# A change to a kernel

A Trainium2 kernel in raw Bass. Each change is traced through the code before it is run; then its result is given, and at the end why.

## The inputs

From the reference program:

~~~python
D_MODEL = 2048
BATCH = 1
SEQ = 256
DEPTH = 1
NUM_MIXERS = 2
N_GLA_LAYERS = (DEPTH + NUM_MIXERS - 1) // NUM_MIXERS
N_GDN_LAYERS = DEPTH // NUM_MIXERS
EPS = 1e-6
CHUNK = 64
PLE_DIM = 256
D_FF = ((8 * D_MODEL + 3 * 256 - 1) // (3 * 256)) * 256
GLA_HEADS = 4
GLA_DK = D_MODEL // (2 * GLA_HEADS)
GLA_DV = D_MODEL // GLA_HEADS
GLA_KEY_DIM = GLA_HEADS * GLA_DK
GLA_VAL_DIM = GLA_HEADS * GLA_DV
GLA_GATE_RANK = 16
GLA_GATE_NORM = 16.0
GLA_PROJ = 2 * GLA_KEY_DIM + 2 * GLA_VAL_DIM + 2 * GLA_GATE_RANK
GDN_QK_HEADS = D_MODEL // 128
GDN_V_HEADS = 2 * GDN_QK_HEADS
GDN_DK = 128
GDN_DV = 128
GDN_KEY_DIM = GDN_QK_HEADS * GDN_DK
GDN_VAL_DIM = GDN_V_HEADS * GDN_DV
GDN_CONV_DIM = 2 * GDN_KEY_DIM + GDN_VAL_DIM
CONV_W = 5
GDN_PROJ = GDN_CONV_DIM + GDN_VAL_DIM + 4 * GDN_V_HEADS
MLSTM_HEADS = 8
MLSTM_WIDTH = D_MODEL
MLSTM_HEAD_DIM = MLSTM_WIDTH // MLSTM_HEADS
QK_CONV_WIDTH = 4
POOL_GROUPS = 4
POOL_WIDTH = D_MODEL // 2
POOL_WINDOWS = (2, 4, 8, 16)
def setup_inputs(seed=0):
    out = dict(first_inputs(seed))
    for name, value in second_inputs(seed + 1).items():
        if name != "x":
            out[name + "_2"] = value
    return out
def setup_inputs(seed=0):
    import zlib
    import numpy as np
    out = dict(_drawn_inputs(seed))
    spreads = {}
    factors = {'ple_norm': 5.636, 'mlstm_i_bias_2': 64.0, 'qk_conv_b_2': 8.0, 'mlstm_norm_w_2': 3.043}
    for name, (base, spread) in spreads.items():
        noise = np.random.default_rng([zlib.crc32(name.encode()), seed]).standard_normal(out[name].shape)
        drawn = base * np.exp(spread * noise) if base else spread * noise
        out[name] = jnp.asarray(drawn.astype(out[name].dtype))
    for name, factor in factors.items():
        out[name] = (out[name] * factor).astype(out[name].dtype)
    return out
~~~

## The kernel

This version passes the check below. Parts that the changes do not touch are left out, as marked.

~~~python
from contextlib import ExitStack
import concourse.bass as bass
from concourse import mybir
F32 = mybir.dt.float32
F32R = mybir.dt.float32r
BF16 = mybir.dt.bfloat16
I8 = mybir.dt.int8
ACT = mybir.ActivationFunctionType
ALU = mybir.AluOpType
AX = mybir.AxisListType
P = 128
T = 256
D = 2048
EPS = 1e-6
DFF = 5632
HF = 256
NC = 512
RAW_SLOTS = 8
HL_SLOTS = 4
LAG = 3
# ... lines 21 to 26 stand in the diff
TOTALS = T - 4
KF, QB, QF, KB = range(4)
MH, MD = 8, 256
VW = 258
POOL_WINDOWS = (2, 4, 8, 16)
GAIN_ROWS = 16
VEC = {"mixer_norm": (0, GAIN_ROWS)}
_at = GAIN_ROWS
for _name, _rows in (("gla_out_norm", 4), ("ffn_norm", 16), ("ple_norm", 16),
                     ("final_norm", 16), ("norm_pre", 16), ("pool_scale", 8), ("mlstm_norm", 16)):
    VEC[_name] = (_at, _rows)
    _at += _rows
VEC_ROWS = _at
class Job:
    def __init__(self, name, n, granules, width=NC, per_granule=1):
# ... lines 42 to 45 left out
def plan():
    full = granules(16)
    jobs = [
        Job("lr", 1, granules(16, 16), 2 * RANK), Job("qk", 4, full), Job("v", 4, full), Job("og", 4, full),
        Job("wo", 4, full),
        Job("f1", 12, full, NC, 2), Job("f1o", 4, granules(24)),
        Job("f2", 10, full, NC, 2), Job("f2o", 4, granules(20)),
# ... lines 53 to 55 left out
        Job("oz", 8, full, NC, 2), Job("gb", 4, full), Job("ga", 4, full),
# ... lines 57 to 68 left out
    for name, n, split in (
            ("x", 4, 1), ("lr0", 1, 0), ("lr", 1, 0), ("qk", 4, 0), ("vec", 1, 0), ("o", 4, 0), ("y", 4, 1),
# ... lines 71 to 78 left out
def build(nc, x, p, mixer_norm, gla_w_in, gla_w_gate_up, gla_b_gate, gla_out_norm, gla_w_out,
# ... lines 80 to 83 left out
    JOBS, J = plan()
# ... lines 85 to 88 left out
    qkv_at = 5 * D + 2 * MH
    SRC = {
        "lr": (gin, lambda n: 2 * GK + 2 * D), "qk": (gin, lambda n: n * NC),
        "v": (gin, lambda n: 2 * GK + n * NC), "og": (gin, lambda n: 2 * GK + D + n * NC),
        "wo": (rows(gla_w_out), lambda n: n * NC),
        "f1": (fin, lambda n: n * HF), "f1o": (fout[:, 0:24, :], lambda n: n * NC),
        "f2": (fin, lambda n: (n + 12) * HF), "f2o": (fout[:, 24:44, :], lambda n: n * NC),
        "pp": (rows(ple_w_proj), lambda n: n * NC), "pg": (rows(ple_w_gate), lambda n: n * NC),
        "ub": (win, lambda n: qkv_at + n * NC), "zb": (win, lambda n: qkv_at + 1024 + n * NC),
        "pool": None,
        "if": (win, lambda n: 5 * D), "qk2": (win, lambda n: n * NC),
        "v2": (win, lambda n: 2 * D + n * NC), "oz": (win, lambda n: 3 * D + n * MD),
        "gb": (win, lambda n: qkv_at + 2048 + D + n * NC), "ga": (win, lambda n: qkv_at + 2048 + n * NC),
        "pb": (rows(w_pool), lambda n: n * NC), "pm": (rows(w_mlstm), lambda n: n * NC),
        "out": (rows(w_out2), lambda n: n * NC),
    }
    SECOND_HALF = {"f1": DFF, "f2": DFF, "oz": D}
    ctx = ExitStack()
    with ctx:
        base = (nc.sbuf_base + 63) // 64 * 64
        used_to = [base]
        def at(name, shape, dt, offset):
            return nc.alloc_sbuf_tensor_at(name, shape, dt, offset=offset)
        def own(name, shape, dt, size):
            offset = used_to[0]
# ... lines 114 to 120 stand in the diff
        xb_hi, xb_at = own("xb_hi", [P, 16, T], F32R, 16384)
        xb_lo, _ = own("xb_lo", [P, 16, T], F32R, 16384)
        H, h_at = own("H", [P, 2, D], F32, 16384)
        ident, _ = own("ident", [P, P], F32, 512)
        vec, _ = own("vec", [P, VEC_ROWS], F32, 4 * VEC_ROWS)
        cbias, _ = own("cbias", [P, 32], F32, 128)
        cw, _ = own("cw", [P, P], F32, 512)
        ssq, _ = own("ssq", [P, 6, 2, 4], F32, 192)
        msq, _ = own("msq", [P, 8, 2], F32, 64)
        rstd, _ = own("rstd", [P, 8, 2], F32, 64)
        S2 = 6
        half, _ = own("half", [P, 16], F32, 64)
        hss, _ = own("hss", [P, 16], F32, 64)
        hms, _ = own("hms", [P, 16], F32, 64)
        hrs, _ = own("hrs", [P, 16], F32, 64)
        junk, _ = own("junk", [P, NC], BF16, 1024)
        ov = used_to[0]
        room = nc.sbuf_usable_end - ov
        V = at("V", [P, 2, D], F32, xb_at)
        low = at("low", [P, 2 * GH, 2 * T], F32, xb_at)
        G = at("G", [P, GH, 2, 2, T], F32, xb_at + 16384)
        vec_raw = at("vec_raw", [P, 3, P], F32, h_at)
        gain_raw = at("gain_raw", [GAIN_ROWS, P], F32, xb_at + 16384)
        junk2 = at("junk2", [P, NC], F32, xb_at)
        o = ov
        stage = at("stage", [P, 2, NC], F32, o); o += 4096
        gates_at = o
        gates = at("gates", [P, 2, NC], F32, o); o += 4096
        phase = o
        qkT = at("qkT", [P, 16, T], F32, o); o += 16384
        A_T = at("A_T", [P, 2, 4, P], F32, o); o += 4096
# ... lines 152 to 172 stand in the diff
        small = o + 8192
        o += 16384
        U = at("U", [P, 2, 1024], F32, o)
        ZB = at("ZB", [P, 2, 1024], F32, o + 8192)
        VA = at("VA", [P, 2, MH, VW], F32, o)
        GA = at("GA", [P, 2, D], F32, o); o += 2 * MH * VW * 4
        yb_hi = at("yb_hi", [P, 8, T], F32R, o)
        npw_bc = at("npw_bc", [P, D], F32, o); o += 8192
        yb_lo = at("yb_lo", [P, 8, T], F32R, o); o += 8192
        W = at("W", [P, 384], F32, o); o += 1536
        PT = at("PT", [P, 384], F32, o); o += 1536
        aR = at("aR", [MH, T], F32, o); o += 1024
# ... lines 185 to 203 left out
        OUT = at("OUT", [P, 2, D], F32, xb_at)
        acc = [[ctx.enter_context(nc.psum_tensor(f"acc{a}{b}", [P, NC], F32)) for b in range(2)]
               for a in range(2)]
        tp = [ctx.enter_context(nc.psum_tensor(f"tp{b}", [P, NC], F32)) for b in range(2)]
        mx = [ctx.enter_context(nc.psum_tensor(f"mx{b}", [P, NC], F32)) for b in range(2)]
        def sem(name):
            return ctx.enter_context(nc.semaphore(name))
        landed = [sem(f"landed{i}") for i in range(RAW_SLOTS)]
        hi_ready, lo_ready, consumed = sem("hi_ready"), sem("lo_ready"), sem("consumed")
        evac = [sem("evac0"), sem("evac1")]
        tp_ready = sem("tp_ready")
        tp_read = [sem("tp_read0"), sem("tp_read1")]
        xt_hi = sem("xt_hi")
        ms_ready, rstd_ready, squared = sem("ms_ready"), sem("rstd_ready"), sem("squared")
        loads = {k: sem(f"load_{k}") for k in (
            "ident", "gain", "vec", "masks", "diag", "wgu", "xagain", "p", "fn", "windows", "gbias",
            "npw", "out")}
        x_landed = [sem(f"x_landed{i}") for i in range(4)]
        act_self, dve_self = sem("act_self"), sem("dve_self")
# ... lines 223 to 228 stand in the diff
        tree_ready, decay_ready, totals_ready = sem("tree_ready"), sem("decay_ready"), sem("totals_ready")
        xq_ready, xk_ready, x_ready = sem("xq_ready"), sem("xk_ready"), sem("x_ready")
        keys_ready = sem("keys_ready")
        p_ready, a_ready = sem("p_ready"), sem("a_ready")
        ho_ms, ho_rstd = sem("ho_ms"), sem("ho_rstd")
        f_gate = sem("f_gate")
        sgp_ready, h_ready = sem("sgp_ready"), sem("h_ready")
        hf_ready = [sem("hf_ready0"), sem("hf_ready1")]
        s2_ready = sem("s2_ready")
        abs_ready, ln_ready, logf_ready, scan_ready, em_ready = (
            sem("abs_ready"), sem("ln_ready"), sem("logf_ready"), sem("scan_ready"), sem("em_ready"))
        qk2_ready = sem("qk2_ready")
        oz_sg, oz_prod = sem("oz_sg"), sem("oz_prod")
        s_ready, w_ready, wexp_ready, wmask_ready, pt_ready = (
            sem("s_ready"), sem("w_ready"), sem("wexp_ready"), sem("wmask_ready"), sem("pt_ready"))
        ya_ready = [sem("ya_ready0"), sem("ya_ready1")]
        merged_ready = [sem("merged_ready0"), sem("merged_ready1")]
        x2_ready, y_ready = sem("x2_ready"), sem("y_ready")
# ... lines 247 to 251 left out
        def cols(n, size=NC):
            return slice(n * size, (n + 1) * size) if isinstance(n, int) else bass.ds(n * size, size)
# ... lines 254 to 270 left out
        DEST = {"x": (xa_hi, xa_lo), "y": (xb_hi, xb_lo), "wo": (xa_hi, xa_lo), "f2o": (xb_hi, xb_lo),
                "pg": (xa_hi, xa_lo), "ub": (xb_hi, xb_lo), "ya": (xb_hi, xb_lo), "pm": (xa_hi, xa_lo),
                "pool": (yb_hi, yb_lo), "pt": (pT_hi, pT_lo), "f1": (hid_hi, hid_lo), "f2": (hid_hi, hid_lo)}
        def xt_part(job, part, k):
            src = {"f1o": "f1", "f2o": "f2", "lr": "x", "qk": "x", "v": "x", "og": "x", "wo": "y", "f1": "wo", "f2": "wo",
# ... lines 276 to 293 left out
        def block_totals(h, i, odd):
            if i == 0:
                per_block = G[:, h, :, :, :].rearrange("p z c t -> p (z c) t")
            else:
                per_block = totals[:, 4 * h:4 * h + 4, total_at(i):total_at(i) + (T >> i)]
# ... lines 299 to 315 left out
        def after_head(name, n):
            if (name, n) == ("og", 1):
                return GH - 1
# ... lines 319 to 327 left out
        SQ = {"x": 0, "gla": 4, "wo": 4 + 2 * GH, "f2o": 12 + 2 * GH, "pg": 20 + 2 * GH,
              "mlstm": 36 + 2 * GH, "out": 36 + 2 * GH + 2 * MH}
        X_BANKS = [acc[0][0], acc[0][1], mx[0], mx[1], acc[1][0], acc[1][1], tp[0], tp[1]]
        @block.sync
        def _(sp):
            sp.dma_start(ident[:, :], c_ident).then_inc(loads["ident"], 16)
            for n in range(4):
                sp.dma_start(H[:, :, cols(n)], x[0, :, cols(n)].rearrange("(t p) d -> p t d", p=P)) \
                    .then_inc(x_landed[n], 16)
            def load(job, n, j, ns):
# ... lines 338 to 340 left out
                if not (isinstance(g, int) and g < RAW_SLOTS):
                    sp.wait_ge(lo_ready, g - RAW_SLOTS + 1)
                dst = raw[:, slot, 0:kc * job.w].rearrange("p (k n) -> p k n", k=kc)
                if job.name == "pool":
                    sp.dma_start(dst, pool_w[0, n, k0 * P:(k0 + 1) * P, :].rearrange("(k p) c -> p k c", p=P)) \
                        .then_inc(landed[slot], 16)
                    return
                src, first = SRC[job.name]
                if job.dmas == 2:
                    for a in range(2):
                        c = first(n) + a * SECOND_HALF[job.name]
                        sp.dma_start(dst[:, :, a * HF:(a + 1) * HF],
                                     src[:, k0:k0 + kc, bass.ds(c, HF)]).then_inc(landed[slot], 16)
                else:
                    sp.dma_start(dst, src[:, k0:k0 + kc, bass.ds(first(n), job.w)]) \
# ... lines 356 to 364 stand in the diff
                    sp.dma_start(diag2[:, :], c_diag).then_inc(loads["diag"], 16)
                if j == 7:
                    sp.wait_ge(squared, SQ["x"] + 4)
                    sp.wait_ge(squared_too, 4)
                    sp.wait_ge(x_turned, 8)
                    sp.dma_start(vec_raw[:, 0, :], conv_w[0].rearrange("w (f p) -> (w f) p", p=P)) \
                        .then_inc(loads["vec"], 16)
                    at_row = GAIN_ROWS
                    for ap in (gla_out_norm, ffn_norm, ple_norm, final_norm, norm_pre, pool_scale, mlstm_norm):
                        flat = ap if len(ap.shape) == 1 else ap[0]
                        n = flat.shape[0] // P
                        sp.dma_start(vec_raw[at_row:at_row + n, 1, :], flat.rearrange("(f p) -> f p", p=P)) \
                            .then_inc(loads["vec"], 16)
                        at_row += n
                    sp.dma_start(vec_raw[0:32, 2, :], conv_b[0].rearrange("(f p) -> f p", p=P)) \
                        .then_inc(loads["vec"], 16)
            for job in JOBS:
                if job.name in LOOPED:
                    for j in range(job.G):
                        load(job, 0, j, 0)
                    with sp.Fori(0, loop_passes(job)) as i:
# ... lines 386 to 390 left out
                else:
                    for n in range(job.n):
                        for j in range(job.G):
                            load(job, n, j, n)
                            if (job.name, n) == ("qk", 0):
                                constants_after(j)
            for n in range(4):
                for t in range(2):
                    sp.wait_ge(y_ready, 2 * n + t + 1)
                    sp.dma_start(out[0, t * P:(t + 1) * P, cols(n)], OUT[:, t, cols(n)]) \
                        .then_inc(loads["out"], 16)
            sp.wait_ge(loads["out"], 16 * 8)
# ... lines 403 to 409 stand in the diff
                nc.gpsimd.tensor_tensor(rstd[:, i, :], msq[:, i, :], half[:, 0:2], ALU.pow) \
                    .then_inc(rstd_ready, 1)
            def head_root(h):
                pool.wait_ge(ho_ms, h + 1)
                nc.gpsimd.tensor_tensor(hrs[:, 2 * h:2 * h + 2], hms[:, 2 * h:2 * h + 2], half[:, 0:2],
                                        ALU.pow).then_inc(ho_rstd, 1)
            inverse_root(0)
            for h in range(GH):
                head_root(h)
            inverse_root(1)
            inverse_root(2)
            for n in range(4):
# ... lines 422 to 428 left out
            pool.wait_ge(tp_ready, 2 * (J["pg"].r0 + 4))
# ... lines 430 to 443 left out
            pool.wait_ge(ho_ms, GH + 1)
# ... lines 445 to 447 left out
        def _(act):
            def split_hi(job, n, j, ns):
# ... lines 450 to 452 left out
                slot, hl = sg % RAW_SLOTS, sg % HL_SLOTS
                visit = n if job.name in LOOPED else (n * job.G + j) // RAW_SLOTS
                act.wait_ge(landed[slot], visit * (16 * job.dmas) + job.landed0[slot] + 16 * job.dmas)
                if not (isinstance(g, int) and g < HL_SLOTS):
                    act.wait_ge(consumed, g - HL_SLOTS + 1)
                nc.scalar.copy(w_hi[:, hl, 0:kc * job.w], raw[:, slot, 0:kc * job.w]).then_inc(hi_ready, 1)
            def xt_high(name, n, k_of, scale, full):
                r = J[name].r0 + n
                hi = DEST[name][0]
                for b in range(2):
                    act.wait_ge(tp_ready, 2 * r + b + 1)
                    k = k_of(b)
                    if scale is None:
                        ins = nc.scalar.copy(hi[:, bass.ds(k, full), :],
# ... lines 467 to 477 left out
            def evacuate(job, n, ns):
# ... lines 479 to 483 left out
                if name == "lr":
                    nc.scalar.copy(stage[0:2 * RANK, 0, 0:P], a[0][0:2 * RANK, 0:P]).then_inc(evac[0], 1)
                elif name in ("qk", "v", "qk2", "v2", "ub", "pp"):
                    w = job.w
                    scale = None if name == "pp" else rstd[:, 0 if name in ("qk", "v") else S2, 0:1]
                    dst = {"qk": stage, "qk2": stage, "v": V, "v2": VA, "ub": U, "pp": PPJ}[name]
                    src = a[0][:, 0:w]
                    if name in ("qk", "qk2"):
                        act.wait_ge(tp_ready, stage_free(job, n))
# ... lines 493 to 503 left out
                    if scale is None:
                        nc.scalar.copy(dst, src).then_inc(evac[0], 1)
# ... lines 506 to 550 left out
            def evacuate_transposed(job, n):
                name = job.name
                if name == "qk":
                    act.wait_ge(tp_ready, 2 * (job.r0 + n) + 1)
                    nc.scalar.activation(qkT[:, 4 * n:4 * n + 2, :],
                                         tp[0][:, :].rearrange("p (k t) -> p k t", k=2), ACT.Copy,
                                         scale=GDK ** -0.5 if n < 2 else 1.0).then_inc(tp_read[0], 1)
                elif name == "og":
                    for b in range(2):
                        act.wait_ge(tp_read[b], J["vec"].r0 + 1)
# ... lines 561 to 569 left out
            def qk2_silu(n):
                for b in range(2):
                    act.wait_ge(tp_read[b], J["qk2"].r0 + n + 1)
# ... lines 573 to 580 left out
            def decays(h):
                act.wait_ge(tree_ready, h // 2 + 1)
                own = G[:, h, :, :, :].rearrange("p z c t -> p (z c t)")
                nc.scalar.activation(own, own, ACT.Exp, scale=1.0 / GATE_NORM).then_inc(decay_ready, 1)
            def total_decays(h):
                act.wait_ge(tree_ready, 2 + len(LEVELS) - 2)
                own = totals[:, 4 * h:4 * h + 4, :].rearrange("p q b -> p (q b)")
                nc.scalar.activation(own, own, ACT.Exp, scale=1.0 / GATE_NORM).then_inc(totals_ready, 1)
            def gla_keys(h):
                if h:
                    act.wait_ge(p_ready, score(h, -1))
                else:
                    for b in range(2):
                        act.wait_ge(tp_read[b], J["qk"].r0 + 4)
                for a in (KF, KB):
                    ins = nc.scalar.copy(X[:, a, :, :], qkT[:, 8 + 2 * h:10 + 2 * h, :])
                ins.then_inc(xk_ready, 1)
            def gla_merge(h, i):
                act.wait_ge(x_ready, h * len(LEVELS) + i)
                for a, odd in ((KF, 0), (KB, 1)):
                    blocks = [ap.rearrange("p c (b two l) -> p c b two l", two=2, l=LEVELS[i])[:, :, :, odd, :]
                              for ap in (keys[:, :, :], X[:, a, :, :])]
                    ins = nc.scalar.copy(blocks[0], blocks[1])
                ins.then_inc(keys_ready, 1)
            def gla_squares(h):
                for t in range(2):
                    act.wait_ge(tp_ready, 2 * (J["o"].r0 + h) + t + 1)
                    squares(SQ["gla"] + 2 * h + t, hss[:, 2 * h + t:2 * h + t + 1], tp[t][:, :])
            def mlstm_squares(h):
                for t in range(2):
                    act.wait_ge(tp_read[t], J["num"].r0 + h + 1)
                    squares(SQ["mlstm"] + 2 * h + t, hss[:, 2 * h + t:2 * h + t + 1], VA[:, t, h, 0:MD])
            def after_split(job, n, j, ns):
# ... lines 614 to 616 left out
                if name == "qk" and n == 0 and j < 4:
                    squares(SQ["x"] + j, ssq[:, 0, 0, j:j + 1], H[:, 0, cols(j)])
                if name == "qk" and n == 2:
                    gk_exp_of(j)
                if name == "qk" and n == 3:
# ... lines 622 to 626 left out
                if name == "v" and n == 1 and j < GH - 1:
# ... lines 628 to 653 left out
                if pj is not None and pj.name == "pg" and j == 6:
                    for t in range(2):
                        act.wait_ge(hf_ready[t], pn + 1)
                        squares(SQ["pg"] + 4 * pn + 2 + t, ssq[:, 4, t, pn:pn + 1], H[:, t, cols(pn)])
                if name == "f2o" and n == 1 and j == JV(job, "") - 1:
                    xt_high("pt", 0, lambda b: b, None, 1)
                if pj is not None and j == JV(job, pj.name):
                    evacuate_transposed(pj, pn)
                if name == "qk" and n == 0 and j == 5:
                    act.wait_ge(rstd_ready, 1)
                    act.wait_ge(tp_ready, 2 * J["lr0"].r0 + 1)
                    nc.scalar.activation(stage[:, 0, P:P + 2 * RANK], tp[0][:, 0:2 * RANK], ACT.Copy,
                                         scale=rstd[:, 0, 0:1]).then_inc(tp_read[0], 1)
# ... lines 667 to 675 stand in the diff
                    act.wait_ge(act_self, 1)
                    nc.scalar.activation(lnf[:, :, :], lnf[:, :, :], ACT.Ln, bias=1.0).then_inc(ln_ready, 1)
                if name == "qk2" and n == 1 and j == 3:
                    act.wait_ge(scan_ready, 1)
                    nc.scalar.activation(emR[:, :], mR[:, :], ACT.Exp, scale=-1.0).then_inc(em_ready, 1)
                if name == "og" and n == 1 and j == LAG + 2:
                    act.wait_ge(p_ready, GH * (SCORES + 1))
                    act.wait_ge(xq_ready, GH)
                    act.wait_ge(xk_ready, GH)
                    act.dma_start(xagain[:, :, :], x[0].rearrange("(t p) d -> p t d", p=P)) \
                        .then_inc(loads["xagain"], 16)
                if name == "f2o" and n == 0 and j == job.G - 1:
                    for t in range(2):
                        act.wait_ge(evac[t], E(J["f2"], 9))
                    act.dma_start(p_tok[:, :, :], p[0, 0].rearrange("(t p) d -> p t d", p=P)) \
                        .then_inc(loads["p"], 16)
                if name == "pp" and n == 1:
                    act.wait_ge(consumed, done(J["f2o"], 3))
                    act.dma_start(fn_bc[:, :], final_norm.rearrange("(a d) -> a d", a=1)
                                  .broadcast_to([P, D])).then_inc(loads["fn"], 16)
                if name == "ub" and n == 0 and j == 7:
                    act.wait_ge(sgp_ready, 4)
                    act.dma_start(windows[:, :, :], c_windows.rearrange("p (g t) -> p g t", g=4)) \
                        .then_inc(loads["windows"], 16)
                    act.dma_start(gate_bias[:, 0:MH], i_bias.broadcast_to([P, MH])) \
                        .then_inc(loads["gbias"], 16)
                    act.dma_start(gate_bias[:, MH:2 * MH], f_bias.broadcast_to([P, MH])) \
                        .then_inc(loads["gbias"], 16)
                if name == "pm" and n == 0 and j == 0:
                    act.wait_ge(consumed, done(J["pb"], 3))
                    act.dma_start(npw_bc[:, :], norm_post.broadcast_to([P, D])).then_inc(loads["npw"], 16)
            act.dma_start(gain_raw[:, :], mixer_norm[0].rearrange("(f p) -> f p", p=P)).then_inc(loads["gain"], 16)
            act.wait_ge(gain_ready, 1)
            for i in range(8):
# ... lines 710 to 714 left out
                if i == 4:
                    split_hi(J["lr"], 0, 0, 0)
            for job in JOBS:
                def column_tile(n, ns):
                    for j in range(job.G):
                        if job.name != "lr":
# ... lines 721 to 733 left out
        def _(pe):
            def product(job, n, j, ns):
                g = gran(job, n, j)
                k0, kc = job.gr[j]
                hl = (job.g0 + ns * job.G + j) % HL_SLOTS
# ... lines 739 to 743 left out
                if ns == 0:
                    for r, b in needs(job, j):
                        pe.wait_ge(tp_read[b], r + 1)
                pe.wait_ge(lo_ready, g + 1)
                for kk in range(kc):
                    k = k0 + kk
                    if job.name == "lr" and k % 2 == 0:
                        pe.wait_ge(x_split, k // 2 + 1)
                    kx = 2 * n + k if job.name == "pool" else k
                    hi = w_hi[:, hl, kk * w:(kk + 1) * w]
# ... lines 754 to 756 left out
                    if job.name in ("lr", "if"):
# ... lines 758 to 772 left out
            def bank(r, b):
                if not isinstance(r, int) or r > 0:
                    pe.wait_ge(tp_read[b], r)
            def transpose_round(r, src_of, per_bank=2):
                for b in range(2):
# ... lines 778 to 782 left out
                    ins.then_inc(tp_ready, 1)
            def transposes(job, n):
                name = job.name
                if name not in ("lr", "qk", "og", "qk2", "pm", "wo", "f2o", "pg", "f1", "f2", "pool", "ub", "if"):
# ... lines 787 to 795 left out
                if name in ("lr", "if"):
                    r, w = J[name + "0"].r0, job.w
                    for t in range(2):
                        bank(r, t)
                        nc.tensor.transpose(tp[t][:, 0:w], stage[0:w, t, 0:P], ident[0:w, 0:w]) \
                            .then_inc(tp_ready, 1)
                elif name in ("qk", "qk2", "pm"):
                    transpose_round(r, lambda f, t: stage[:, t, f * P:(f + 1) * P])
                elif name in ("og", "wo", "f2o", "pg"):
                    transpose_round(r, lambda f, t: H[:, t, n * NC + f * P:n * NC + (f + 1) * P])
                elif name in ("f1", "f2", "pool"):
                    transpose_round(r, lambda f, t: stage[:, t, f * P:(f + 1) * P], 1)
                elif name == "ub":
                    pe.wait_ge(loads["windows"], 16)
                    for b in range(2):
# ... lines 811 to 818 left out
                        ins.then_inc(tp_ready, 1)
            def vectors():
                r = J["vec"].r0
                pe.wait_ge(loads["vec"], 16 * 9)
                bank(r, 0)
                nc.tensor.transpose(tp[0][:, 0:P], vec_raw[:, 0, :], ident[:, :])
                nc.tensor.transpose(tp[0][:, P:P + 32], vec_raw[0:32, 2, :], ident[0:32, 0:32]).then_inc(tp_ready, 1)
                bank(r, 1)
                nc.tensor.transpose(tp[1][:, 0:VEC_ROWS], vec_raw[0:VEC_ROWS, 1, :],
                                    ident[0:VEC_ROWS, 0:VEC_ROWS]).then_inc(tp_ready, 1)
            def lr_back():
                r = J["lr"].r0
                for z in range(2):
                    for t in range(2):
                        bank(r, t)
                    for t in range(2):
                        ins = nc.tensor.transpose(tp[z][0:RANK, t * P:(t + 1) * P],
                                                  stage[:, t, P + z * RANK:P + (z + 1) * RANK], ident[:, :])
                    ins.then_inc(tp_ready, 1)
            def gk_piece(i):
                h, z = i // 2, i % 2
# ... lines 840 to 851 stand in the diff
                if m < 2:
                    pe.wait_ge(gk_read, 2 * GH)
                else:
                    pe.wait_ge(a_ready, m - 1)
                return mx[m % 2]
            def gla_diagonal(h):
                if h == 0:
                    for b in range(2):
                        pe.wait_ge(tp_read[b], J["qk"].r0 + 4)
                to = score_bank(score(h, -1))
                for t in range(2):
                    s = slice(t * P, (t + 1) * P)
# ... lines 864 to 887 left out
            def gla_output(h):
# ... lines 889 to 891 left out
                for it in range(2):
# ... lines 893 to 896 left out
                    ins.then_inc(tp_ready, 1)
# ... lines 898 to 911 left out
            def mlstm_output(h):
# ... lines 913 to 919 left out
                nc.tensor.matmul(tp[0][:, 0:MD + 1], PT[:, 0:P], VA[:, 0, h, 0:MD + 1],
                                 start=True, stop=True).then_inc(tp_ready, 1)
                bank(r, 1)
                nc.tensor.matmul(tp[1][:, 0:MD + 1], PT[:, P:T], VA[:, 0, h, 0:MD + 1], start=True, stop=False)
                nc.tensor.matmul(tp[1][:, 0:MD + 1], PT[:, T:T + P], VA[:, 1, h, 0:MD + 1],
                                 start=False, stop=True).then_inc(tp_ready, 1)
            def mlstm_gates():
                r = J["if"].r0
                pe.wait_ge(logf_ready, 1)
                for b, src in ((0, gi[:, :, 0:MH]), (1, logf[:, :, :])):
# ... lines 930 to 932 left out
                    ins.then_inc(tp_ready, 1)
            def mlstm_columns():
                r = J["if"].r0 + 1
                pe.wait_ge(em_ready, 1)
                for b, src in ((0, bR), (1, emR)):
# ... lines 938 to 941 left out
                    ins.then_inc(tp_ready, 1)
            def after_granule(job, n, j, ns):
                name = job.name
                pj, pn = (job.prev, job.prev.n - 1 if job.prev else 0) if ns == 0 else (job, n - 1)
                if name == "qk" and n == 1:
# ... lines 947 to 964 left out
                if name == "f2o" and n == 1 and j == 2:
                    pe.wait_ge(loads["p"], 16)
                    transpose_round(J["pt"].r0, lambda f, t: p_tok[:, t, f * P:(f + 1) * P], 1)
                if name == "qk" and n == 0 and j == 6:
# ... lines 969 to 975 left out
            pe.wait_ge(loads["ident"], 16)
            pe.wait_ge(loads["gain"], 16)
# ... lines 978 to 1004 left out
        def _(dve):
# ... lines 1006 to 1010 left out
            def split_lo(job, n, j, ns):
# ... lines 1012 to 1014 left out
                slot, hl = sg % RAW_SLOTS, sg % HL_SLOTS
                dve.wait_ge(hi_ready, g + 1)
                nc.vector.tensor_tensor(w_lo[:, hl, 0:kc * job.w], raw[:, slot, 0:kc * job.w],
                                        w_hi[:, hl, 0:kc * job.w].bitcast(F32), ALU.subtract) \
                    .then_inc(lo_ready, 1)
            def xt_low(name, n, k_of, scale, full):
                hi, lo = DEST[name]
                for b in range(2):
                    dve.wait_ge(xt_hi, J[name].x0 + 2 * n + b + 1)
                    k = k_of(b)
                    if scale is None:
                        ins = nc.vector.tensor_tensor(
                            lo[:, bass.ds(k, full), :],
                            tp[b][:, 0:full * T].rearrange("p (k t) -> p k t", k=full),
                            hi[:, bass.ds(k, full), :].bitcast(F32), ALU.subtract)
                    else:
                        for f in range(full):
                            ins = nc.vector.scalar_tensor_tensor(
                                out=lo[:, k + f, :], in0=tp[b][:, f * T:(f + 1) * T], scalar=scale(k + f),
                                in1=hi[:, k + f, :].bitcast(F32), op0=ALU.mult, op1=ALU.subtract)
                    ins.then_inc(tp_read[b], 1)
            def mean_square(i, count):
                dve.wait_ge(squared, count)
                settle(nc.vector.tensor_reduce(msq[:, i, :], ssq[:, i, :, :], AX.X, ALU.add))
                nc.vector.tensor_scalar(msq[:, i, :], msq[:, i, :], 1.0 / D, EPS, ALU.mult, ALU.add) \
                    .then_inc(ms_ready, 1)
            def evacuate(job, n, ns):
# ... lines 1042 to 1046 left out
                if name == "lr":
                    dve.wait_ge(evac[0], E(job, 0))
                    nc.vector.tensor_copy(stage[0:2 * RANK, 1, 0:P], a[0][0:2 * RANK, P:T]).then_inc(evac[1], 1)
                elif name in ("qk", "v", "qk2", "v2", "ub", "pp"):
                    w = job.w
                    scale = None if name == "pp" else rstd[:, 0 if name in ("qk", "v") else S2, 1:2]
                    dst = {"qk": stage, "qk2": stage, "v": V, "v2": VA, "ub": U, "pp": PPJ}[name]
                    src = a[1][:, 0:w]
                    if name in ("qk", "qk2"):
                        dve.wait_ge(tp_ready, stage_free(job, n))
# ... lines 1057 to 1070 left out
                elif name in ("wo", "f1o", "f2o"):
                    if name == "wo":
                        dve.wait_ge(loads["xagain"], 16)
# ... lines 1074 to 1077 left out
                elif name in ("f1", "f2"):
                    dve.wait_ge(tp_ready, 2 * (job.r0 + n))
# ... lines 1080 to 1084 left out
                elif name == "pool":
                    for t in range(2):
                        dve.wait_ge(evac[t], E(J["zb"], 1))
                    dve.wait_ge(tp_ready, 2 * (job.r0 + n))
# ... lines 1089 to 1091 left out
                elif name == "if":
                    dve.wait_ge(tp_ready, 2 * J["if0"].r0)
# ... lines 1094 to 1096 left out
                elif name == "og":
                    for t in range(2):
                        dve.wait_ge(og_silu, 2 * n + t + 1)
                        dve.wait_ge(tp_read[t], J["o"].r0 + n + 1)
# ... lines 1101 to 1117 left out
                elif name == "pm":
# ... lines 1119 to 1121 left out
                    dve.wait_ge(tp_ready, 2 * (job.r0 + n))
# ... lines 1123 to 1126 left out
                elif name == "out":
                    dve.wait_ge(loads["npw"], 16)
# ... lines 1129 to 1132 left out
            def evacuate_transposed(job, n):
                name = job.name
                if name == "qk":
                    dve.wait_ge(tp_ready, 2 * (job.r0 + n) + 2)
                    nc.vector.tensor_scalar(qkT[:, 4 * n + 2:4 * n + 4, :],
                                            tp[1][:, :].rearrange("p (k t) -> p k t", k=2),
                                            GDK ** -0.5 if n < 2 else 1.0, None, ALU.mult) \
                        .then_inc(tp_read[1], 1)
                elif name == "og":
                    xt_low("y", n, lambda b: 4 * n + 2 * b, lambda k: vcol("gla_out_norm", k % 4), 2)
                elif name in ("wo", "f2o", "pg"):
                    xt_low(name, n, lambda b: 4 * n + 2 * b, lambda k: vcol(NORM_OF[name], k), 2)
                elif name in ("ub", "pm"):
                    xt_low(name, n, lambda b: 4 * n + 2 * b, None, 2)
                elif name in ("f1", "f2"):
                    xt_low(name, n, lambda b: 2 * n + b, None, 1)
# ... lines 1149 to 1157 stand in the diff
                if n:
                    dve.wait_ge(qk2_ready, 2 * n)
                for tap in range(3, -1, -1):
                    s = 3 - tap
                    for f in range(2):
                        k = 4 * n + 2 * b + f
                        w = cw[:, tap * 32 + k:tap * 32 + k + 1]
                        src = tp[b][:, f * T:(f + 1) * T - s]
                        dst = conv[:, 2 * b + f, s:T]
                        if tap == 3:
                            ins = nc.vector.tensor_scalar(dst, src, w, cbias[:, k:k + 1], ALU.mult, ALU.add)
                        else:
# ... lines 1170 to 1173 left out
                ins.then_inc(tp_read[b], 1)
            def gk_read_of(i):
# ... lines 1176 to 1178 left out
                nc.vector.scalar_tensor_tensor(out=piece(i), in0=low[:, i, :], scalar=2.0, in1=mx[i % 2][:, :],
                                               op0=ALU.mult, op1=ALU.subtract).then_inc(gk_read, 1)
            def vectors():
                dve.wait_ge(tp_ready, 2 * J["vec"].r0 + 2)
                nc.vector.tensor_copy(vec[:, GAIN_ROWS:VEC_ROWS], tp[1][:, GAIN_ROWS:VEC_ROWS]).then_inc(tp_read[1], 1)
                nc.vector.tensor_copy(cbias[:, :], tp[0][:, P:P + 32])
                nc.vector.tensor_copy(cw[:, :], tp[0][:, 0:P]).then_inc(tp_read[0], 1)
            def gk_decay(i):
                dve.wait_ge(gk_ln, i + 1)
                nc.vector.tensor_tensor(piece(i), low[:, i, :], piece(i), ALU.subtract).then_inc(g_ready, 1)
            def pair_sums(s):
                if s < 2:
                    dve.wait_ge(g_ready, 4 * s + 4)
                    dve.wait_ge(gk_ready, 2 * GH)
                    lines = slice(8 * s, 8 * s + 8)
                    below = G[:, 2 * s:2 * s + 2, :, :, :].rearrange("p h z c t -> p (h z c) t")
                    i = 1
                else:
                    dve.wait_ge(tree_ready, s)
                    lines = slice(0, 4 * GH)
                    below = totals[:, :, total_at(s - 1):total_at(s - 1) + (T >> (s - 1))]
                    i = s
                pairs = below.rearrange("p q (b two) -> p q b two", two=2)
                nc.vector.tensor_tensor(totals[:, lines, total_at(i):total_at(i) + (T >> i)],
                                        pairs[:, :, :, 0], pairs[:, :, :, 1], ALU.add).then_inc(tree_ready, 1)
            def gla_queries(h):
# ... lines 1205 to 1207 left out
                else:
                    for b in range(2):
                        dve.wait_ge(tp_read[b], J["qk"].r0 + 4)
# ... lines 1211 to 1214 left out
            def gla_grow(h, i):
# ... lines 1216 to 1222 left out
                for first, odd in ((QF, 1), (KF, 0)):
                    own = block_halves(first, odd, LEVELS[i])
                    ins = nc.vector.tensor_tensor(own, own, block_totals(h, i, 1 - odd), ALU.mult)
                ins.then_inc(x_ready, 1)
            def gla_diagonal(h):
                m = score(h, -1)
                dve.wait_ge(p_ready, m + 1)
                if h == 0:
                    dve.wait_ge(loads["diag"], 16)
                elif h >= 2:
                    dve.wait_ge(tp_ready, 2 * (J["o"].r0 + h - 1))
# ... lines 1234 to 1237 left out
            def gla_place(h, i):
# ... lines 1239 to 1244 left out
                else:
                    if h == 0 and i == 0:
                        dve.wait_ge(loads["masks"], 16)
# ... lines 1248 to 1260 left out
            def gla_normed(h):
                dve.wait_ge(ho_rstd, h + 1)
                for t in range(2):
                    nc.vector.tensor_scalar(H[:, t, cols(h)], tp[t][:, :], hrs[:, 2 * h + t:2 * h + t + 1], None,
                                            ALU.mult).then_inc(tp_read[t], 1)
# ... lines 1266 to 1272 left out
            def mlstm_probs(h):
                dve.wait_ge(wmask_ready, 2 * (h + 1))
                if h:
                    dve.wait_ge(tp_ready, 2 * (J["num"].r0 + h))
                nc.vector.scalar_tensor_tensor(out=PT[:, :], in0=mx[0][:, 0:T + P], scalar=MD ** -0.5,
                                               in1=W[:, :], op0=ALU.mult, op1=ALU.mult).then_inc(pt_ready, 1)
            def mlstm_divide(h):
                r = J["num"].r0 + h
                dve.wait_ge(tp_ready, 2 * r + 2)
# ... lines 1282 to 1290 left out
                for t in range(2):
                    nc.vector.tensor_scalar(VA[:, t, h, 0:MD], tp[t][:, 0:MD], rden[:, t:t + 1], None,
                                            ALU.mult).then_inc(tp_read[t], 1)
            def mlstm_gated(n):
                dve.wait_ge(ho_rstd, GH + 1)
                dve.wait_ge(tp_ready, 2 * (J["ya"].r0 + n))
# ... lines 1297 to 1304 left out
            def mlstm_forget():
                dve.wait_ge(loads["gbias"], 32)
                for t in range(2):
                    dve.wait_ge(tp_ready, 2 * J["if0"].r0 + t + 1)
                    nc.vector.scalar_tensor_tensor(
                        out=gi[:, t, :], in0=tp[t][:, 0:2 * MH], scalar=rstd[:, S2, t:t + 1],
                        in1=gate_bias[:, :], op0=ALU.mult, op1=ALU.add).then_inc(tp_read[t], 1)
                for t in range(2):
                    dve.wait_ge(tp_read[t], J["if0"].r0 + 1)
# ... lines 1314 to 1316 left out
            def mlstm_log_forget():
                dve.wait_ge(ln_ready, 1)
                nc.vector.scalar_tensor_tensor(out=logf[:, :, :], in0=gi[:, :, MH:2 * MH], scalar=0.0,
                                               in1=lnf[:, :, :], op0=ALU.min, op1=ALU.subtract) \
                    .then_inc(logf_ready, 1)
            def mlstm_scans():
                r = J["if"].r0
                dve.wait_ge(tp_ready, 2 * r + 2)
                dve.wait_ge(ones_set, 2)
                settle(nc.vector.tensor_copy(iR[:, :], tp[0][0:MH, 0:T]))
                nc.vector.tensor_copy(fR[:, :], tp[1][0:MH, 0:T]).then_inc(tp_read[1], 1)
                dve.wait_ge(tp_read[1], r + 1)
                settle(nc.vector.tensor_tensor_scan(Fc[:, :], ones8[:, :], fR[:, :], 0.0, ALU.mult, ALU.add))
                settle(nc.vector.tensor_tensor_scan(mR[:, :], fR[:, :], iR[:, :], 0.0, ALU.add, ALU.max))
                nc.vector.tensor_tensor(bR[:, :], iR[:, :], Fc[:, :], ALU.subtract).then_inc(tp_read[0], 1)
                nc.vector.tensor_tensor(aR[:, :], Fc[:, :], mR[:, :], ALU.subtract).then_inc(scan_ready, 1)
            def mlstm_columns():
                r = J["if"].r0 + 1
                dve.wait_ge(tp_ready, 2 * r + 2)
                nc.vector.tensor_copy(bT[:, :, :], tp[0][:, 0:2 * MH].rearrange("p (t h) -> p t h", t=2)) \
                    .then_inc(tp_read[0], 1)
                nc.vector.tensor_copy(emT[:, :, :], tp[1][:, 0:2 * MH].rearrange("p (t h) -> p t h", t=2)) \
                    .then_inc(tp_read[1], 1)
            def second_norms():
# ... lines 1341 to 1345 left out
                nc.vector.tensor_scalar(msq[:, 4, :], msq[:, 4, :], 1.0 / D, EPS, ALU.mult, ALU.add) \
# ... lines 1347 to 1350 left out
            def after_split(job, n, j, ns):
# ... lines 1352 to 1354 left out
                if name == "qk" and n == 0 and j < 4:
# ... lines 1356 to 1360 left out
                if name == "qk" and n == 0 and j == 4:
                    dve.wait_ge(squared_too, 4)
                    mean_square(0, SQ["x"] + 4)
                if name == "qk" and n == 1 and j >= LAG:
# ... lines 1365 to 1367 left out
                if name == "qk" and n == 2 and j < LAG:
                    gk_read_of(j - LAG + 8)
                if name == "qk" and n == 3 and j:
                    gk_decay(j - 1)
                if name == "v" and n == 0:
                    for s in ((), (0,), (1,), (2,), (3, 4), (5, 6), (), ())[j]:
                        pair_sums(s)
                    if j == 0:
                        gk_decay(2 * GH - 1)
# ... lines 1377 to 1403 left out
                if pj is not None and pj.name == "pg" and j == 5:
                    dve.wait_ge(loads["fn"], 16)
                    for t in range(2):
                        dve.wait_ge(squared, SQ["pg"] + 4 * pn + t + 1)
                        nc.vector.tensor_tensor(H[:, t, cols(pn)], H[:, t, cols(pn)], fn_bc[:, cols(pn)],
# ... lines 1409 to 1415 left out
                if name == "qk" and n == 0 and j == 5:
                    dve.wait_ge(rstd_ready, 1)
                    dve.wait_ge(tp_ready, 2 * J["lr0"].r0 + 2)
                    nc.vector.tensor_scalar(stage[:, 1, P:P + 2 * RANK], tp[1][:, 0:2 * RANK], rstd[:, 0, 1:2],
                                            None, ALU.mult).then_inc(tp_read[1], 1)
                if name == "qk" and n == 0 and j == 7:
# ... lines 1422 to 1447 left out
            for i in range(8):
                dve.wait_ge(xt_hi, i + 1)
                for f in range(2):
                    ins = nc.vector.scalar_tensor_tensor(
                        out=xa_lo[:, 2 * i + f, :], in0=X_BANKS[i][:, f * T:(f + 1) * T],
                        scalar=vcol("mixer_norm", 2 * i + f), in1=xa_hi[:, 2 * i + f, :].bitcast(F32),
                        op0=ALU.mult, op1=ALU.subtract)
                ins.then_inc(x_split, 1)
                if i == 4:
                    split_lo(J["lr"], 0, 0, 0)
            for job in JOBS:
                def column_tile(n, ns):
                    for j in range(job.G):
                        if job.name != "lr":
# ... lines 1462 to 1501 left out
_INS = ["x", "p", "mixer_norm", "gla_w_in", "gla_w_gate_up", "gla_b_gate", "gla_out_norm", "gla_w_out",
# ... lines 1503 to 1508 left out
def kernel(**inputs):
# ... lines 1510 to 1523 left out
    args.append(nc.dram_tensor("out_y", (1, T, D), F32, kind="ExternalOutput").ap())
# ... lines 1525 to 1527 left out
~~~

## The check

Each version is built for the chip and then run in the instruction-level simulator with its race detector on. The run must end, and the outputs must be finite and agree with the reference within bounds. A version can fail by a data race, a semaphore race, a deadlock, NaN or inf, wrong values, a read of memory that it has not written, or a refusal by the build. The simulator fills memory that was never written with NaN and refuses most reads of bytes that still belong to an earlier tile.

## Change 1, to the kernel above

~~~diff
--- before.py
+++ after.py
@@ -21,6 +21,8 @@
 GH, GDK, GDV = 4, 256, 512
 GK = GH * GDK
 RANK = 16
+LO_ROWS, HI_ROWS = 32, 64
+GATE_ROWS = HI_ROWS + RANK + 1
 GATE_NORM = 16.0
 LEVELS = [1, 2, 4, 8, 16, 32, 64]
 SCORES = len(LEVELS) + 1
@@ -114,7 +116,7 @@
             used_to[0] += (size + 31) // 32 * 32
             return at(name, shape, dt, offset), offset
         raw, _ = own("raw", [P, RAW_SLOTS, 2 * NC], F32, RAW_SLOTS * 4096)
-        w_hi, _ = own("w_hi", [P, HL_SLOTS, 2 * NC], F32R, HL_SLOTS * 4096)
+        w_hi, w_hi_at = own("w_hi", [P, HL_SLOTS, 2 * NC], F32R, HL_SLOTS * 4096)
         w_lo, _ = own("w_lo", [P, HL_SLOTS, 2 * NC], F32R, HL_SLOTS * 4096)
         xa_hi, xa_at = own("xa_hi", [P, 16, T], F32R, 16384)
         xa_lo, _ = own("xa_lo", [P, 16, T], F32R, 16384)
@@ -152,21 +154,23 @@
         X = at("X", [P, 4, 2, T], F32, o); o += 8192
         keys = at("keys", [P, 2, T], F32, o); o += 2048
         masks = at("masks", [P, 7, 2 * P], I8, o); o += 7 * 256
-        wgu = at("wgu", [RANK + 1, 2, GK], F32, o)
-        lrT = at("lrT", [RANK + 1, 2, T], F32, o + 8192)
-        totals = at("totals", [P, 4 * GH, TOTALS], F32, o); o += 4 * GH * TOTALS * 4
+        totals = at("totals", [P, 4 * GH, TOTALS], F32, o)
+        wgu = at("wgu", [GATE_ROWS, 2, GK], F32, o); o += 8192
+        wgu_split = at("wgu_split", [GATE_ROWS, 2, GK], F32R, o); o += 8192
+        lrT = at("lrT", [GATE_ROWS, 2, T], F32R, o); o += 2048
         diag2 = at("diag2", [P, 2 * P], F32, o); o += 1024
         assert o - ov <= room, (o - ov, room)
         xagain = at("xagain", [P, 2, D], F32, phase)
-        o = phase
+        hid_at = phase + (w_hi_at - phase) % NC
+        o = hid_at
         hid_hi = at("hid_hi", [P, 24, T], F32R, o); o += 24576
         hid_lo = at("hid_lo", [P, 24, T], F32R, o); o += 24576
         assert o - ov <= room, (o - ov, room)
-        pT_hi = at("pT_hi", [P, 2, T], F32R, phase + 20 * 1024)
-        pT_lo = at("pT_lo", [P, 2, T], F32R, phase + 24576 + 20 * 1024)
+        pT_hi = at("pT_hi", [P, 2, T], F32R, hid_at + 20 * 1024)
+        pT_lo = at("pT_lo", [P, 2, T], F32R, hid_at + 24576 + 20 * 1024)
         p_tok = at("p_tok", [P, 2, T], F32, gates_at)
         PPJ = at("PPJ", [P, 2, D], F32, phase)
-        fn_bc = at("fn_bc", [P, D], F32, phase + 24576)
+        fn_bc = at("fn_bc", [P, D], F32, hid_at + 24576)
         o = phase
         GB = at("GB", [P, 2, D], F32, o)
         windows = at("windows", [P, 4, 384], F32, o)
@@ -223,6 +227,7 @@
         half_set, ones_row_set, ones_set = sem("half_set"), sem("ones_row_set"), sem("ones_set")
         x_turned, x_split, gain_turned, gain_ready, squared_too = (
             sem("x_turned"), sem("x_split"), sem("gain_turned"), sem("gain_ready"), sem("squared_too"))
+        wgu_zero, wgu_hi, wgu_ready, lr_hi = sem("wgu_zero"), sem("wgu_hi"), sem("wgu_ready"), sem("lr_hi")
         gk_ready, gk_read, gk_min, gk_exp, gk_ln, g_ready = (
             sem("gk_ready"), sem("gk_read"), sem("gk_min"), sem("gk_exp"), sem("gk_ln"), sem("g_ready"))
         og_silu = sem("og_silu")
@@ -356,9 +361,11 @@
                         .then_inc(landed[slot], 16)
             def constants_after(j):
                 if j == 4:
-                    sp.dma_start(wgu[0:RANK, :, :], gla_w_gate_up[0].rearrange("z r d -> r z d")) \
-                        .then_inc(loads["wgu"], 16)
-                    sp.dma_start(wgu[RANK:RANK + 1, :, :], gla_b_gate).then_inc(loads["wgu"], 16)
+                    sp.wait_ge(wgu_zero, 1)
+                    for a in (0, LO_ROWS, HI_ROWS):
+                        sp.dma_start(wgu[a:a + RANK, :, :], gla_w_gate_up[0].rearrange("z r d -> r z d")) \
+                            .then_inc(loads["wgu"], 16)
+                        sp.dma_start(wgu[a + RANK:a + RANK + 1, :, :], gla_b_gate).then_inc(loads["wgu"], 16)
                 if j == 5:
                     sp.dma_start(masks[:, :, :], c_masks.rearrange("p (a i) -> p a i", a=7)) \
                         .then_inc(loads["masks"], 16)
@@ -403,7 +410,13 @@
         @block.gpsimd
         def _(pool):
             nc.gpsimd.memset(half[:, :], -0.5).then_inc(half_set, 1)
-            nc.gpsimd.memset(lrT[:, :, :], 1.0).then_inc(ones_row_set, 1)
+            nc.gpsimd.memset(wgu[:, :, :], 0.0).then_inc(wgu_zero, 1)
+            pool.wait_ge(wgu_zero, 1)
+            nc.gpsimd.memset(lrT[0:LO_ROWS, :, :].bitcast(F32), 1.0).then_inc(ones_row_set, 1)
+            pool.wait_ge(ones_row_set, 1)
+            nc.gpsimd.memset(lrT[LO_ROWS:HI_ROWS, :, :].bitcast(F32), 0.0).then_inc(ones_row_set, 1)
+            pool.wait_ge(ones_row_set, 2)
+            nc.gpsimd.memset(lrT[HI_ROWS:GATE_ROWS, :, :].bitcast(F32), 1.0).then_inc(ones_row_set, 1)
             pool.wait_ge(half_set, 1)
             def inverse_root(i):
                 pool.wait_ge(ms_ready, i + 1)
@@ -667,9 +680,14 @@
                 if name == "gb" and j == 7:
                     xt_high("ya", n, lambda b: 4 * n + 2 * b, lambda k: vcol("mlstm_norm", k), 2)
                 if name == "qk" and n == 0 and j == 7:
-                    act.wait_ge(tp_ready, 2 * J["lr"].r0 + 1)
-                    act.wait_ge(ones_row_set, 1)
-                    nc.scalar.copy(lrT[0:RANK, 0, :], tp[0][0:RANK, 0:T]).then_inc(tp_read[0], 1)
+                    act.wait_ge(ones_row_set, 3)
+                    for z in range(2):
+                        act.wait_ge(tp_ready, 2 * J["lr"].r0 + z + 1)
+                        for a in (0, HI_ROWS):
+                            nc.scalar.copy(lrT[a:a + RANK, z, :], tp[z][0:RANK, 0:T]).then_inc(lr_hi, 1)
+                if name == "qk" and n == 0 and j == 6:
+                    act.wait_ge(loads["wgu"], 96)
+                    nc.scalar.copy(wgu_split[:, :, :], wgu[:, :, :]).then_inc(wgu_hi, 1)
                 if name == "qk2" and n == 0 and j == 6:
                     act.wait_ge(abs_ready, 1)
                     nc.scalar.activation(lnf[:, :, :], minus_abs_f[:, :, :], ACT.Exp).then_inc(act_self, 1)
@@ -840,12 +858,12 @@
                 if i == 0:
                     for b in range(2):
                         pe.wait_ge(tp_read[b], J["lr"].r0 + 1)
-                    pe.wait_ge(loads["wgu"], 32)
+                    pe.wait_ge(wgu_ready, 1)
                 if i >= 2:
                     pe.wait_ge(gk_read, i - 1)
                 for c in range(2):
                     ins = nc.tensor.matmul(mx[i % 2][:, c * T:(c + 1) * T],
-                                           wgu[:, z, (2 * h + c) * P:(2 * h + c + 1) * P], lrT[:, z, :],
+                                           wgu_split[:, z, (2 * h + c) * P:(2 * h + c + 1) * P], lrT[:, z, :],
                                            start=True, stop=True)
                 ins.then_inc(gk_ready, 1)
             def score_bank(m):
@@ -1149,9 +1167,15 @@
                 elif name == "pool":
                     xt_low(name, n, lambda b: 2 * n + b, lambda k: vcol("pool_scale", k), 1)
             def lr_transposed():
-                dve.wait_ge(tp_ready, 2 * J["lr"].r0 + 2)
-                dve.wait_ge(ones_row_set, 1)
-                nc.vector.tensor_copy(lrT[0:RANK, 1, :], tp[1][0:RANK, 0:T]).then_inc(tp_read[1], 1)
+                dve.wait_ge(wgu_hi, 1)
+                own = slice(HI_ROWS, GATE_ROWS)
+                nc.vector.tensor_tensor(wgu_split[own, :, :], wgu[own, :, :], wgu_split[own, :, :].bitcast(F32),
+                                        ALU.subtract).then_inc(wgu_ready, 1)
+                dve.wait_ge(ones_row_set, 3)
+                for z in range(2):
+                    dve.wait_ge(lr_hi, 2 * z + 2)
+                    nc.vector.tensor_tensor(lrT[LO_ROWS:LO_ROWS + RANK, z, :], tp[z][0:RANK, 0:T],
+                                            lrT[0:RANK, z, :].bitcast(F32), ALU.subtract).then_inc(tp_read[z], 1)
             def convolve(n, b):
                 job = J["qk2"]
                 dve.wait_ge(tp_ready, 2 * (job.r0 + n) + b + 1)
~~~

### Trace

1. The hunks in order.
- Constants: `LO_ROWS` 32, `HI_ROWS` 64, `GATE_ROWS` = 64+16+1 = 81.
- `w_hi_at` keeps the offset of `w_hi`.
- Layout: `wgu` [81,2,1024] F32 at the offset of `totals`, `wgu_split` F32R at +8192, `lrT` [81,2,256] F32R at +16384; `hid_*`, `pT_*`, `fn_bc` move to `hid_at`; `PPJ` stays at `phase`.
- Semaphores `wgu_zero`, `wgu_hi`, `wgu_ready`, `lr_hi`.
- SP: six DMAs into `wgu` at rows 0, 32, 64, after `wgu_zero`.
- Pool: `wgu` zeroed; `lrT` set by three memsets through `.bitcast(F32)`.
- ACT: four copies from `tp[z]` into `lrT`; one copy `wgu` to `wgu_split`.
- PE: `gk_piece` waits `wgu_ready` and multiplies `wgu_split` by `lrT`.
- DVE: `lr_transposed` writes the low parts and increments both `tp_read`.

2. Space and aliases. `totals` takes 16·252·4 = 16128 bytes; the new block takes 8192+8192+2048 = 18432, so the first phase grows by 2304 bytes. That phase from `phase`: 16384+4096+8192+2048+1792+18432+1024 = 51968. `hid_at` shifts by at most 511, so the hid phase is at most 49152+511 = 49663. The value of `room` depends on `nc.sbuf_usable_end`, which is not printed. `totals` overlays `wgu` and the first 7936 bytes of `wgu_split`. Does `pair_sums` overwrite weights still being read? For `s < 2` it holds `dve.wait_ge(gk_ready, 2 * GH)`, which counts all eight pieces. The reads of `wgu` by ACT and DVE precede those matmuls through `wgu_hi` and `wgu_ready`. Closed by that wait. `PPJ` ends at phase+16384, below `pT_hi` at hid_at+20480; `pT_hi` ends at hid_at+22528, below `fn_bc` at hid_at+24576.

3. Semaphore counts. `loads["wgu"]`: 6 DMAs × 16 = 96, and ACT waits for 96, the full count. `wgu_zero` gets one increment, waited at 1 by SP and Pool. `ones_row_set` climbs 1, 2, 3 with a Pool wait between increments, and ACT and DVE wait for 3. `lr_hi` gets four increments from one queue; DVE waits 2 for z=0 and 4 for z=1. `tp_read[0]` loses its ACT increment and gains a DVE one for the same round, so each bank still receives one; PE's `wait_ge(tp_read[b], J["lr"].r0 + 1)` keeps its value.

4. Who writes `wgu` before the copy? Pool zeroes rows 0–80, then DMAs fill rows 0–16, 32–48, 64–80, ordered by `sp.wait_ge(wgu_zero, 1)`. ACT reads all 81 rows after the 96. `wgu_split` is written whole by ACT, and rows 64–80 are rewritten by DVE after `dve.wait_ge(wgu_hi, 1)`. PE reads after `wgu_ready`. No row is left unwritten.

5. `lrT` writers. Pool covers rows 0–31, 32–63, 64–80. ACT overwrites rows 0–15 and 64–79 after `ones_row_set` 3. DVE writes rows 32–47 after the same count and reads rows 0–15 after `lr_hi`. PE reads after `tp_read[b]`, incremented by DVE behind `lr_hi`, so ACT's copies are covered too. PSUM: ACT reads `tp[0]` twice, then `tp[1]` twice; DVE touches `tp[0]` only at `lr_hi` 2 and `tp[1]` only at 4. ACT on `tp[1]` beside DVE on `tp[0]` uses different banks.

6. Deadlock? SP reaches `constants_after(4)` after load j=4 of qk tile 0. That load is granule 5 (lr has one granule), below `RAW_SLOTS`, so it waits for no `lo_ready`. ACT's wait at j=6 is therefore satisfiable. At j=7 ACT now also waits `tp_ready` 2·r0+2; `lr_back` issues both z rounds behind only `bank(r, t)`, and those waits are met by the j=5 copies. DVE waits `wgu_hi` (ACT j=6) and `lr_hi` (ACT j=7). ACT's `split_hi` at j=7 precedes its `after_split`, so DVE's `split_lo` is not held. No cycle forms in the printed lines.

7. Values. Contraction over 81 rows: rows 0–15 give W_hi·x_hi, row 16 gives b_hi·1, rows 17–31 give 0·1. Rows 32–47 give W_hi·x_lo, row 48 gives b_hi·0. Rows 64–79 give W_lo·x_hi, row 80 gives b_lo·1. The sum is W·x + b less the lo·lo term. The arithmetic is sound.

8. DVE operands. The `wgu_split` subtract has both SBUF inputs starting at partition 64. The `lrT` subtract has `in0` in PSUM and one SBUF input at partition 0, so the Trainium skill, "VectorE: DVE Perf Modes", which refuses differing start partitions among SBUF inputs, is met. Outputs start at 32 and 64, on quadrant boundaries, with 16 or 17 partitions. ACT's copy from partition 0 to partition 64 is new; the Trainium skill does not say whether ScalarE may shift the start partition, so this stays open as a second source of refusal.

9. The float32r operand. Both matmul inputs are now F32R tensors. Every other F32R matmul operand in the printed code is produced by an instruction whose output dtype is F32R: `nc.scalar.copy(w_hi[...])`, the subtract into `w_lo[...]`, `xa_lo`. There `.bitcast(F32)` appears only on reads, as in `w_hi[...].bitcast(F32)`. The Trainium skill, "DMA: Bandwidth & Descriptors", treats a float32r destination as a cast from float32, so F32R is a separate format and not just a label. The three memsets write `lrT[...].bitcast(F32)`, an F32 output. Are those bytes overwritten by an F32R producer before the matmul? Only rows 0–15, 32–47, 64–79. Rows 16–31, 48–63 and 80 reach `nc.tensor.matmul(..., lrT[:, z, :])` from an F32 writer. `wgu_split` does not have this exposure: its zeros pass through ACT's F32R copy. The values 1.0 and 0.0 lose nothing in rounding, so the simulator's numbers would be right. The risk is static: a float32r matmul consuming memory whose producer did not round to float32r. The Trainium skill does not state this check in words, but the dtype mismatch between writer and consumer stands in the printed lines.

10. `totals` (F32, written by DVE and ACT) now overlaps `wgu_split` (F32R). The `hid_at` alignment to `w_hi_at` modulo 512 leaves `PPJ`, `pT_hi` and `fn_bc` apart, as step 2 showed.

11. Weighing. Steps 2–7 close races, counts, coverage and values; the riskiest runtime access, `pair_sums` over `wgu_split`, is closed by `gk_ready` ≥ 8. What remains is met at build time, before any schedule: first the F32-typed memsets feeding the F32R matmul operand `lrT`, then the partition-shifting copy and the 2304 bytes of growth. The forecast is a refusal by the build, with a pass as the alternative if the F32 view is accepted.

Verdict before the run: the build refuses it (chance of passing: 42 in 100).

### Result

The version failed with a data race.

~~~text
RaceCondition: Serialization hazard (Pool instruction with Q7 core 0 writing SBUF partitions 64-79 then Pool instruction with Q7 core 4 writing SBUF partitions 64-79): the earlier instruction is Pool instruction #9 and engine Pool is only synchronized with Pool instructions through #8 when the current instruction issues; two Q7 cores both reading, or both writing, the same 16 SBUF partitions at the same time can corrupt data and hang the Pool engine (seen on trn2 hardware). Make the Pool engine wait for the earlier instruction's completion before it issues the current one.
Earlier instruction:
I-1997 :  PL Memset wait:S[ones_row_set]>=2 out=[dt.float32@lrT_85_set+32768:[[512, 17], [1, 512]]] mode=Const constant=1065353216  update:S[ones_row_set]++1
Current instruction:
I-2000 :  PL TensorTensor wait:S[ms_ready]>=1 out=[dt.float32@rstd_63_set:[[16, 128], [1, 2]]] in=[dt.float32@msq_62_set:[[16, 128], [1, 2]], dt.float32@half_64_set:[[16, 128], [1, 2]]] op=AluOpType.pow  update:S[rstd_ready]++1
~~~

## Trying a fix

The message sets Pool's third `lrT` memset, instruction #9, against the first `ALU.pow` of `inverse_root(0)`. The memset writes `lrT[HI_ROWS:GATE_ROWS]`, 17 partitions from 64, and raises `ones_row_set` to 3. Cores are counted from the operand's start partition, so core 0 serves partitions 64-79 there. The pow covers 128 partitions from 0, so core 4 serves the same 64-79. Pool waits for `ones_row_set` at 1 and 2, then only for `half_set` at 1 and `ms_ready` at 1; nothing it waits for counts the third memset, so it is synchronized through #8 only. Change 1 added that memset at start partition 64. The repair can make Pool wait for count 3 before its next compute instruction. One wait after the memset covers every later one. The starts at 0 and 32 already have such waits behind them.

~~~diff
--- before.py
+++ after.py
@@ -418,4 +418,5 @@
             pool.wait_ge(ones_row_set, 2)
             nc.gpsimd.memset(lrT[HI_ROWS:GATE_ROWS, :, :].bitcast(F32), 1.0).then_inc(ones_row_set, 1)
+            pool.wait_ge(ones_row_set, 3)
             pool.wait_ge(half_set, 1)
             def inverse_root(i):
~~~

Pool's own three memsets supply the count of 3, so the new wait cannot deadlock, and it completes the third memset before `inverse_root(0)` or any other Pool instruction. No count or space total changes. The build has already accepted the float32r operand and the growth in space. The remaining risk is a fault later in the run that this early stop hid, such as an unordered access to the enlarged constants or a bound on values. Chance of passing: 83 in 100.

The patched version passed the check.

The pass confirms that Pool's missing wait was the whole fault the check saw; the patched version was not run on a chip. The patch cures the fault: `pool.wait_ge(ones_row_set, 3)` waits for the memset's completion. It gives up only the overlap of that memset with later Pool instructions and keeps every line of the change. The printed Pool lines show no second place to mend.

## Why change 1 failed

The deciding rule comes from the message: two Q7 cores may not both read, or both write, the same 16 partitions unordered, even in different tensors. The Trainium skill, "GPSIMD Engine Reference", adds that consecutive Pool instructions are no barrier. The old `memset(lrT[:, :, :], 1.0)` started at partition 0, like the `pow`, so the same cores served the same partitions. On trn2 the overlap has been seen to corrupt data and hang the engine; whether the cores meet depends on timing.

The trace in hindsight. Step 3 noted that `ones_row_set` "climbs 1, 2, 3 with a Pool wait between increments, and ACT and DVE wait for 3". It never asked what Pool runs after the third increment, and no step visited `inverse_root`. The printed block gave the hint: Pool waits between memsets that share no bytes (`wgu_zero` 1, `ones_row_set` 1 and 2), and then the chain stops at `pool.wait_ge(half_set, 1)`. Step 5 checked the writers and readers of `lrT` and of the PSUM banks behind it, as if disjoint tensors needed no order on Pool. Step 11's "Steps 2–7 close races" was therefore false.

Step 9 raised the refusal that step 11 then forecast. The build accepted the `.bitcast(F32)` memsets, and the patched version keeps them. It also keeps step 8's partition-shifting ACT copy and the 2304 bytes of growth; neither the memsets nor the copy was run on a chip. The sums of step 2 (16128, 18432, 51968, 7936) and the count 96 hold on recount.

To carry over. When a change adds a GpSimd compute instruction or moves the start partition of its operand, count the cores from each operand's start partition, and compare it with the Pool compute instructions before and after it. Where two different cores would both read, or both write, the same 16 partitions, Pool must be ordered behind the earlier instruction's completion before it issues the later one, even where the tensors are disjoint. Where each group of 16 partitions keeps the same core, this rule asks for no wait.
